# A change to a kernel

A Trainium2 kernel in raw Bass. Each change is traced through the code before it is run; then its result is given, and at the end why.

## The inputs

From the reference program:

~~~python
D_MODEL = 1024
BATCH = 1
SEQ = 256
DEPTH = 2
NORM_EPS = 1e-6
ROPE_THETA = 500000.0
A_HEADS = 4
A_HEAD_DIM = 64
A_WIDTH = A_HEADS * A_HEAD_DIM
A_DECAY_LORA = 64
A_ICLR_LORA = 64
A_GATE_LORA = 160
A_GN_EPS = 64e-5
A_SIZES = (A_WIDTH, A_WIDTH, A_WIDTH, A_DECAY_LORA, A_ICLR_LORA, A_GATE_LORA)
A_PROJ = sum(A_SIZES)
B_HEADS = 4
B_HEAD_DIM = 64
B_WIDTH = B_HEADS * B_HEAD_DIM
B_ROT_DIM = B_HEAD_DIM // 4
B_PATTERNS = ((128, 1), (512, 4), (2048, 16))
B_BLOCK = 128
B_PROJ = 3 * B_WIDTH
C_HEADS = 4
C_NOPE_DIM = 128
C_ROPE_DIM = 64
C_V_DIM = 128
C_Q_LORA = 256
C_KV_LORA = 128
C_WIDTH = C_HEADS * C_V_DIM
C_Q_BLOCK = 128
C_PROJ = C_Q_LORA + C_KV_LORA + C_ROPE_DIM
MIX_WIDTH = A_WIDTH + B_WIDTH + C_WIDTH
P_TOTAL = A_PROJ + B_PROJ + C_PROJ
D_FF = ((8 * D_MODEL + 767) // 768) * 256
HEAD_DIM = 64
MEM_HEADS = 4
MEM_WIDTH = MEM_HEADS * HEAD_DIM
SB_HEADS = (D_MODEL - MEM_WIDTH) // (2 * HEAD_DIM)
MOBA_HEADS = SB_HEADS
SB_WIDTH = SB_HEADS * HEAD_DIM
def setup_inputs(seed=0):
    out = dict(first_inputs(seed))
    for name, value in second_inputs(seed + 1).items():
        if name != "x":
            out[name + "_2"] = value
    return out
def setup_inputs(seed=0):
    import zlib
    import numpy as np
    out = dict(_drawn_inputs(seed))
    spreads = {}
    factors = {'attn_norm_g': 2.669,
     'a_decay_up': 5.286,
     'a_k_k': 7.391,
     'a_k_a': 5.259,
     'a_ln_w': 6.452,
     'a_ln_b': 5.55,
     'c_q_norm_g': 8.0,
     'c_kv_norm_g': 8.0,
     'final_norm_g': 2.668,
     'norm_g_2': 5.115,
     'mem_norm_g_2': 8.0,
     'final_norm_g_2': 2.797}
    for name, (base, spread) in spreads.items():
        noise = np.random.default_rng([zlib.crc32(name.encode()), seed]).standard_normal(out[name].shape)
        drawn = base * np.exp(spread * noise) if base else spread * noise
        out[name] = __import__('jax').numpy.asarray(drawn.astype(out[name].dtype))
    for name, factor in factors.items():
        out[name] = (out[name] * factor).astype(out[name].dtype)
    return out
~~~

## The kernel

This version passes the check below. Parts that the changes do not touch are left out, as marked.

~~~python
import math
from contextlib import ExitStack
import numpy as np
import concourse.bass as bass
from concourse import mybir
fp32 = mybir.dt.float32
f32r = mybir.dt.float32r
i32 = mybir.dt.int32
ALU = mybir.AluOpType
ACT = mybir.ActivationFunctionType
AX = mybir.AxisListType
T, D, DEPTH, P = 256, 1024, 2, 128
NT = T // P
KT = D // P
# ... lines 15 to 17 left out
HD = 64
AW = 256
# ... lines 20 to 27 left out
T_WA, T_XG, T_K, T_R, T_V, T_MISC, T_CKV, T_CQ, T_BQ, T_BK = 0, 1, 2, 4, 6, 8, 9, 10, 12, 14
N_PT = 16
# ... lines 30 to 35 left out
Q_G, Q_MU, Q_W0, Q_A0, Q_KK, Q_KA, Q_RK, Q_LW, Q_LB, Q_CQ, Q_CKV, Q_GF = 0, 8, 17, 19, 21, 23, 25, 27, 29, 31, 33, 34
N_PRM = 42
# ... lines 38 to 40 left out
    at = 0
# ... lines 42 to 53 left out
        array, at, w = CONSTS[name]
# ... lines 55 to 107 left out
    ch = p % HD
# ... lines 109 to 116 left out
class Chain:
    def __init__(self, eng, sem, own):
        self.eng, self.sem, self.own, self.count = eng, sem, own, {}
    def post(self, ins, name=None):
        name = name or self.own
        self.count[name] = self.count.get(name, 0) + 1
        ins.then_inc(self.sem(name), 1)
    def sync(self, name=None):
        name = name or self.own
        self.eng.wait_ge(self.sem(name), self.count[name])
    def __call__(self, ins, name=None):
        self.post(ins, name)
        self.sync(name)
# ... lines 130 to 157 left out
def two(ap):
    return ap.rearrange("p (j t) -> p j t", j=2)
def row_of(dram, layer, *index):
    return dram[(bass.ds(layer, 1), *index)].rearrange("a p n -> p (a n)")
class Kernel:
# ... lines 163 to 167 left out
        self.HI = self.sb("act_hi", [P, KT, T], f32r)
        self.LO = self.sb("act_lo", [P, KT, T], f32r)
        self.SS = self.sb("norm_ss", [P, 2 * NT])
        self.RS = self.sb("norm_rs", [P, 2 * NT])
        self.cst_sb = {"both": self.sb("consts_both", [P, WIDTH["both"]])}
        self.banks = [ctx.enter_context(nc.psum_tensor(f"bank{i}", [P, 512], fp32)) for i in range(8)]
    def sb(self, name, shape, dt=fp32, c=None):
        return (c or self.ctx).enter_context(self.nc.sbuf_tensor(name, shape, dt))
    def sem(self, name):
        if name not in self.sems:
            self.sems[name] = self.ctx.enter_context(self.nc.semaphore(name))
        return self.sems[name]
    def cst(self, name):
        array, at, w = CONSTS[name]
        return self.cst_sb[array][:, at:at + w]
# ... lines 183 to 195 left out
    def norm_scale(self, dve, ch, tag, src, xn, n=0):
        V, RS = self.nc.vector, self.RS[:, n:n + NT]
# ... lines 198 to 225 left out
    def mm_channel(self, st, i, bank, HI, LO):
        TE = self.nc.tensor
# ... lines 228 to 235 left out
    def mm_token(self, st, i, outs, ks, HI, LO, first, final):
        TE = self.nc.tensor
# ... lines 238 to 250 left out
class Attention:
# ... lines 252 to 266 left out
    def softmax_max(self, dve, ch, g, kt, scale, bias):
        V, nh = self.K.nc.vector, self.groups[g]
        for t in range(NT):
            n, i = kt[t], nh // 2
            dve.wait_ge(self.K.sem("scores"), NT * g + t + 1)
            for b in range(2):
                src = self.K.banks[(6 if t == 0 else 4) + b][:, 0:i * n].rearrange("p (i n) -> p i n", i=i)
                dst = self.PR[:, t, b:nh:2, 0:n]
                if bias is None:
                    ch.post(V.tensor_scalar(dst, src, scale, None, ALU.mult))
                else:
                    row = bias[t].rearrange("p (i n) -> p i n", i=1).to_broadcast([P, i, n])
                    ch.post(V.scalar_tensor_tensor(dst, src, scale, row, ALU.mult, ALU.add))
            ch.sync()
            V.tensor_reduce(self.NM[:, t, 0:nh], self.PR[:, t, 0:nh, 0:n], AX.X, ALU.max,
                            negate=True).then_inc(self.K.sem("maxes"), 1)
    def softmax_exp(self, act, g, kt):
        for t in range(NT):
            act.wait_ge(self.K.sem("maxes"), NT * g + t + 1)
            for x in range(self.groups[g]):
                pr = self.PR[:, t, x, 0:kt[t]]
                last = self.K.nc.scalar.activation(pr, pr, ACT.Exp, bias=self.NM[:, t, x:x + 1],
                                                   accum_out=self.SU[:, t, x:x + 1])
            last.then_inc(self.K.sem("exps"), 1)
    def softmax_div(self, dve, ch, g, kt):
        V, nh = self.K.nc.vector, self.groups[g]
        for t in range(NT):
            dve.wait_ge(self.K.sem("exps"), NT * g + t + 1)
            ch(V.reciprocal(self.SU[:, t, 0:nh], self.SU[:, t, 0:nh]))
            for x in range(nh):
                pr = self.PR[:, t, x, 0:kt[t]]
                last = V.tensor_scalar(pr, pr, self.SU[:, t, x:x + 1], None, ALU.mult)
            last.then_inc(self.K.sem("probs"), 1)
    def transpose(self, pe, g, kt):
        full = kt[0] == T
        for x in range(self.groups[g]):
            if x == 0:
                pe.wait_ge(self.K.sem("probs"), NT * (g + 1))
            for s in range(NT):
                for t in range(NT):
                    if s * P < kt[t]:
                        at = s * T + (t * P if s == 0 or full else 0)
                        last = self.K.nc.tensor.transpose(
                            self.K.banks[4 + x][:, at:at + P], self.PR[:, t, x, s * P:(s + 1) * P],
                            self.K.cst("ident"))
            last.then_inc(self.K.sem("probs_T"), 1)
    def copy_T(self, act, g, kt):
        w = kt[0] + kt[1]
        for x in range(self.groups[g]):
            act.wait_ge(self.K.sem("probs_T"), self.before(g) + x + 1)
            self.K.nc.scalar.activation(self.PRT[:, x, 0:w], self.K.banks[4 + x][:, 0:w],
                                        ACT.Copy).then_inc(self.K.sem("probs_T_sb"), 1)
    def values(self, pe, g, kt, value, out):
# ... lines 320 to 326 left out
        last.then_inc(self.K.sem("values"), 1)
def block_setup(K):
    nc, io, sem, RT = K.nc, K.io, K.sem, K.RT
    V = nc.vector
    with ExitStack() as c:
# ... lines 332 to 334 left out
        with nc.Block() as block:
            @block.sync
            def _(sp):
                sp.dma_start(K.cst_sb["both"][:, :], io["consts_both"]).then_inc(sem("consts_in"), 16)
# ... lines 339 to 343 left out
            def _(dve):
                ch = Chain(dve, sem, "dve_step")
# ... lines 346 to 366 left out
            def _(act):
                act.wait_ge(sem("angles"), 2)
                act.wait_ge(sem("consts_in"), 16)
                nc.scalar.activation(RT[:, :, :], RT[:, :, :], ACT.Sin, bias=K.cst("zero")).then_inc(sem("tables"), 1)
                act.wait_ge(sem("tables"), 1)
        K.clear()
def block_mix1(K, layer):
    nc, io, sem, cst, banks = K.nc, K.io, K.sem, K.cst, K.banks
    V, S, TE, G = nc.vector, nc.scalar, nc.tensor, nc.gpsimd
    HI, LO, RT = K.HI, K.LO, K.RT
    with ExitStack() as c:
# ... lines 378 to 380 left out
        PRM = K.sb("prm", [P, N_PRM], c=c)
        SML = K.sb("small_w", [P, N_SMALL], c=c)
        UP = SML[:, 0:768].rearrange("p (a c) -> p a c", a=3)
        WUQ = SML[:, 768:2304].rearrange("p (k c) -> p k c", k=2)
        WUKV = SML[:, 2304:3328]
        PJ = K.sb("proj", [P, N_PT, T], c=c)
        DV = K.sb("dil_v", [P, NT, 256], c=c)
        at = Attention(K, c, "1", [4, 4])
        DS = K.sb("shift_diff", [P, 2, T], c=c)
        OMKA = K.sb("one_minus_ka", [P, 2], c=c)
        RW = K.sb("rwkv_bufs", [P, 13, 512], c=c)
        flat = lambda i: RW[:, i, :]
        TH, SX = two(flat(0)), two(flat(1))
        SG, AA, GG = two(flat(2)), two(flat(3)), two(flat(4))
        LDT = flat(0)
        ECE = RW[:, 5:7, :].rearrange("p i (t e c) -> p i t e c", t=2, e=2)
        EN = two(flat(1))
        KK, K2, T1, T2 = two(flat(7)), two(flat(8)), two(flat(2)), two(flat(0))
# ... lines 399 to 401 left out
        YA, YB = two(flat(7)), two(flat(8))
# ... lines 403 to 411 left out
        FR = K.sb("decay_logs", [P, 2, 2, 4], c=c)
        FX = K.sb("decay_between", [P, 3, 2], c=c)
        QK = K.sb("roped", [P, 4, T], c=c)
# ... lines 415 to 421 stand in the diff
        R1, R2 = K.sb("rope_a", [P, 2, T], c=c), K.sb("rope_b", [P, 2, T], c=c)
        XN = GM[:, :, :, :].rearrange("p u e c -> p (u e c)")[:, 0:NT * D].rearrange("p (t d) -> p t d", t=NT)
        prm = lambda q, i=0: PRM[:, q + i:q + i + 1]
        unit = lambda t, h: 4 * t + h
        def rope(src, rot, f, dst, ch, name):
            ch.post(V.tensor_tensor(R1[:, :, :], src, RT[:, 2 * f:2 * f + 1, :].to_broadcast([P, 2, T]), ALU.mult))
            ch(V.tensor_tensor(R2[:, :, :], two(rot), RT[:, 2 * f + 1:2 * f + 2, :].to_broadcast([P, 2, T]), ALU.mult))
            ch(V.tensor_tensor(dst, R1[:, :, :], R2[:, :, :], ALU.add), name)
        def token_mix(dve, ch, q):
# ... lines 431 to 433 left out
            ch.post(V.tensor_tensor(DS[:, 0:n, 1:T], PJ[:, a:a + n, 0:T - 1], PJ[:, a:a + n, 1:T], ALU.subtract))
            ch(V.tensor_scalar(DS[:, 0:n, 0:1], PJ[:, a:a + n, 0:1], -1.0, None, ALU.mult))
            for x, t in enumerate(tiles):
# ... lines 437 to 483 stand in the diff
                for h in range(4):
# ... lines 485 to 487 left out
                    rhs = AR[b, i, t, :, :]
# ... lines 489 to 500 stand in the diff
                    if lv == 0:
# ... lines 502 to 504 left out
                    for x in range(4):
                        u = 4 * t + x
# ... lines 507 to 512 stand in the diff
                        u, col = 4 * t + x, slice(x * P, (x + 1) * P)
# ... lines 514 to 517 left out
            for n, (src, bank) in enumerate(((PJ[:, T_V:T_V + 2, :], 1), (KD, 3), (BD, 1))):
                if n == 2:
                    pe.wait_ge(sem("tokens"), 1)
                for t in range(NT):
                    for i in range(2):
# ... lines 523 to 528 stand in the diff
            for j in range(NJ):
# ... lines 530 to 534 left out
                for i in range(2):
                    TE.matmul(banks[0][rows, i * P:(i + 1) * P], AR[:, i, t, 0, tok], cur[:, i, :],
                              start=True, stop=False)
                    for h in (2 * i, 2 * i + 1):
# ... lines 539 to 544 stand in the diff
                                     RSB[:, h * HD:(h + 1) * HD], start=True, stop=True)
# ... lines 546 to 554 left out
                for i in range(2):
                    col = slice(i * T + j * CL, i * T + (j + 1) * CL)
                    TE.matmul(banks[3][:, col], cur[:, i, :], AR[:, i, t, 1, tok], start=True, stop=False)
                    for h in (2 * i, 2 * i + 1):
# ... lines 559 to 561 left out
                        last = TE.matmul(o, USB[:, t, h * HD:(h + 1) * HD], GM[:, unit(t, h), 3, tok],
                                         start=False, stop=True)
# ... lines 564 to 612 stand in the diff
                if j == 0:
                    act.wait_ge(sem("zeroed"), 4)
# ... lines 615 to 645 stand in the diff
                                   ALU.add), "fx_sum")
            dve.wait_ge(sem("decays"), 4)
# ... lines 648 to 653 left out
            dve.wait_ge(sem("rk_sum"), 1)
# ... lines 655 to 659 left out
            for u in range(8):
                dve.wait_ge(sem("grams"), u + 1)
# ... lines 662 to 671 stand in the diff
                g = slice(4 * t, 4 * t + 4)
                dve.wait_ge(sem("inv_prod"), n + 1)
                if n < 8:
                    ch(V.tensor_tensor(XI[:, g, :], XI[:, g, :], banks[2 * t + 1][:, :].rearrange("p (u c) -> p u c", u=4),
# ... lines 676 to 681 stand in the diff
                dve.wait_ge(sem("delta"), j + 1)
                ch(V.tensor_tensor(STM[:, :, :], banks[2][:, 0:256].rearrange("p (i c) -> p i c", i=2),
                                   cst("blk").rearrange("p (a c) -> p a c", a=1).to_broadcast([P, 2, P]), ALU.mult))
                ch(V.tensor_tensor(STM[:, :, :], STM[:, :, :], STB[j % 2][:, :, :], ALU.add))
                for i in range(2):
# ... lines 687 to 695 stand in the diff
            for i in range(2):
                ch.post(V.tensor_scalar(YA[:, i, :], YA[:, i, :], prm(Q_LW, i), prm(Q_LB, i), ALU.mult, ALU.add))
            ch.sync()
            ch(V.tensor_tensor(YA[:, :, :], YA[:, :, :], BON[:, :, :], ALU.add))
# ... lines 700 to 706 stand in the diff
                    g = slice(4 * t, 4 * t + 4)
# ... lines 708 to 716 left out
            G.memset(USB, 0.0).then_inc(sem("zeroed"), 1)
# ... lines 718 to 756 stand in the diff
                        last = TE.matmul(banks[bank][:, j * T:(j + 1) * T],
                                         WUQ[:, k, (2 * n + j) * P:(2 * n + j + 1) * P], CN[:, 1 + k, :],
                                         start=(k == 0), stop=(k == 1))
                last.then_inc(sem("lat_out"), 1)
            for j in range(2):
# ... lines 762 to 778 stand in the diff
                tok = slice(t * P, (t + 1) * P)
# ... lines 780 to 818 stand in the diff
        with nc.Block() as block:
            @block.sync
            def _(sp):
                sp.dma_start(PRM[:, :], row_of(io["prm"], layer, slice(None), slice(None))).then_inc(sem("prm_in"), 16)
                st.load(sp, 0, row_of(io["w_mix1"], layer, 0, slice(None), slice(None)))
                st.load(sp, 1, row_of(io["w_mix1"], layer, 1, slice(None), slice(None)))
                sp.dma_start(K.cst_sb["first"][:, :], io["consts_first"]).then_inc(sem("consts_in"), 16)
                sp.dma_start(SML[:, :], row_of(io["small"], layer, slice(None), slice(None))).then_inc(sem("small_in"), 16)
# ... lines 827 to 829 left out
            def _(pe):
                K.norm_transpose(pe, "", XN)
                pe.wait_ge(sem("h_lo"), KT)
                for q in range(C_IN1):
# ... lines 834 to 836 left out
                    bank = banks[4 + q % 4]
                    if q < C_IN1 - 1:
# ... lines 839 to 849 stand in the diff
                    K.mm_token(st, C_IN1 + q, [[banks[2 * n + t][:, :]] for t in range(NT)],
# ... lines 851 to 856 stand in the diff
                act.wait_ge(sem("prm_in"), 16)
                K.norm_hi(act, "", PRM[:, Q_G:Q_G + KT], HI)
                for q in range(C_IN1):
                    act.wait_ge(st.chunk_used, q + 1)
# ... lines 861 to 869 stand in the diff
            def _(dve):
                ch = Chain(dve, sem, "dve_step")
# ... lines 872 to 875 left out
                K.norm_lo(dve, "", PRM[:, Q_G:Q_G + KT], HI, LO)
                for q in range(C_IN1):
# ... lines 878 to 887 stand in the diff
# ... lines 888 to 892 left out
            def _(pool):
                pool.wait_ge(sem("consts_in"), 16)
                rwkv_pool(pool)
        K.clear()
def block_ffn(K, layer):
    nc, io, sem, cst, banks = K.nc, K.io, K.sem, K.cst, K.banks
    V, S, TE = nc.vector, nc.scalar, nc.tensor
    HI, LO = K.HI, K.LO
    with ExitStack() as c:
# ... lines 902 to 931 left out
        def load(sp):
            sp.dma_start(GF[:, :], row_of(io["prm"], layer, slice(None), slice(Q_GF, Q_GF + KT))).then_inc(sem("g_in"), 16)
            for i in range(N):
                st.load(sp, i, row_of(io["w_ffn"], layer, i, slice(None), slice(None)))
        with nc.Block() as block:
            @block.sync
            def _(sp):
# ... lines 939 to 963 left out
            def hi_T(act, b):
                for q in range(FBLOCKS[b] // T):
                    n = 2 * b + q
                    act.wait_ge(sem("gated_T"), n + 1)
                    S.activation(GHI[:, 4 * b + 2 * q:4 * b + 2 * q + 2, :], two(banks[6 + q][:, :]),
                                 ACT.Copy).then_inc(sem("gated_hi"), 1)
            def lo_T(dve, b):
                for q in range(FBLOCKS[b] // T):
                    dve.wait_ge(sem("gated_hi"), 2 * b + q + 1)
                    k = slice(4 * b + 2 * q, 4 * b + 2 * q + 2)
                    V.tensor_tensor(GLO[:, k, :], two(banks[6 + q][:, :]), GHI[:, k, :].bitcast(fp32),
                                    ALU.subtract).then_inc(sem("gated_lo"), 1)
# ... lines 976 to 993 left out
                                                 bias=cst("zero")).then_inc(sem("gate_used"), 1)
# ... lines 995 to 1036 left out
    nc, sem, X = K.nc, K.sem, K.X
# ... lines 1038 to 1060 left out
def block_mix2(K, layer):
    nc, io, sem, cst, banks = K.nc, K.io, K.sem, K.cst, K.banks
    V, S, TE, G = nc.vector, nc.scalar, nc.tensor, nc.gpsimd
    HI, LO = K.HI, K.LO
# ... lines 1065 to 1070 left out
        PRM = K.sb("prm2", [P, 2 * KT], c=c)
# ... lines 1072 to 1077 left out
        PJ = K.sb("proj2", [P, N_PT2, T], c=c)
        PV = K.sb("proj2_v", [P, 3, NT, 256], c=c)
        at = Attention(K, c, "2", [4, 2, 4])
# ... lines 1081 to 1116 left out
            ch = Chain(act, sem, "act_step")
# ... lines 1118 to 1127 left out
                S.activation(LL[:, h, :], LL[:, h, :], ACT.Exp, bias=cst("zero")).then_inc(sem("sb_w"), 1)
# ... lines 1129 to 1155 left out
                          start=True, stop=True).then_inc(sem("turned"), 1)
            pe.wait_ge(sem("roped"), 3)
# ... lines 1158 to 1176 left out
                dve.wait_ge(sem("turned"), i + 1)
# ... lines 1178 to 1181 left out
                ch(V.tensor_tensor(src, R1[:, :, :], R2[:, :, :], ALU.add), "roped")
# ... lines 1183 to 1186 left out
                dve.wait_ge(sem("values"), g + 1)
# ... lines 1188 to 1226 left out
                pe.wait_ge(sem("consts_in"), 16)
# ... lines 1228 to 1252 left out
                             bias=cst("zero")).then_inc(sem("gates"), 1)
# ... lines 1254 to 1270 left out
                dve.wait_ge(sem("consts_in"), 16)
# ... lines 1272 to 1282 left out
                pool.wait_ge(sem("consts_in"), 16)
# ... lines 1284 to 1300 left out
    layers, k, _ = w.shape
# ... lines 1302 to 1325 left out
    parts, at = [], 0
# ... lines 1327 to 1337 left out
    prm = [a["attn_norm_g"], mu, a["a_w0"], a["a_a0"], a["a_k_k"], a["a_k_a"], a["a_r_k"].reshape(DEPTH, AW),
           a["a_ln_w"], a["a_ln_b"], a["c_q_norm_g"], a["c_kv_norm_g"], a["ffn_norm_g"]]
# ... lines 1340 to 1378 left out
~~~

## The check

Each version is built for the chip and then run in the instruction-level simulator with its race detector on. The run must end, and the outputs must be finite and agree with the reference within bounds. A version can fail by a data race, a semaphore race, a deadlock, NaN or inf, wrong values, a read of memory that it has not written, or a refusal by the build. The simulator fills memory that was never written with NaN and refuses most reads of bytes that still belong to an earlier tile.

## Change 1, to the kernel above

~~~diff
--- before.py
+++ after.py
@@ -415,7 +415,7 @@
         CN = QK[:, 0:3, :]
         CQN = PJ[:, T_K:T_K + 4, :]
         CKN = PJ[:, T_BQ:T_BQ + 4, :]
-        CQR = PJ[:, T_V:T_V + 2, :]
+        CQR = PJ[:, T_CQ:T_CQ + 2, :]
         CKR = PJ[:, T_WA:T_WA + 2, :]
         CV = K.sb("lat_v", [P, NT, 512], c=c)
         SQ = CV[:, :, :].rearrange("p t c -> p (t c)")[:, 0:768].rearrange("p (j t) -> p j t", j=3)
@@ -437,47 +437,52 @@
                 ch.post(V.scalar_tensor_tensor(PJ[:, t, :], DS[:, x, :], prm(Q_MU, t), PJ[:, t, :],
                                                ALU.mult, ALU.add), "mixed")
             ch.sync("mixed")
-        def rwkv_pe(pe):
-            pe.wait_ge(sem("small_in"), 16)
-            pe.wait_ge(sem("lora_in"), 1)
-            for i in range(2):
-                last = TE.matmul(banks[0][:, i * T:(i + 1) * T], UP[0:64, 0, i * P:(i + 1) * P],
-                                 TH[0:64, 0, :], start=True, stop=True)
-            last.then_inc(sem("lora_out"), 1)
-            for i in range(2):
-                last = TE.matmul(banks[1][:, i * T:(i + 1) * T], UP[64:128, 0, i * P:(i + 1) * P],
-                                 PJ[64:128, T_WA, :], start=True, stop=True)
-            last.then_inc(sem("lora_out"), 1)
-            pe.wait_ge(sem("xg_sig"), 2)
-            for i in range(2):
-                for s in range(2):
-                    last = TE.matmul(banks[2][:, i * T:(i + 1) * T], UP[:, 1 + s, i * P:(i + 1) * P],
-                                     SX[:, s, :], start=(s == 0), stop=(s == 1))
-            last.then_inc(sem("lora_out"), 1)
-            pe.wait_ge(sem("sigmoids"), 2)
-            for t in range(NT):
+        def rwkv_pe_prep(pe, q):
+            if q == 5:
+                pe.wait_ge(sem("small_in"), 16)
+                pe.wait_ge(sem("lora_in"), 1)
                 for i in range(2):
-                    last = TE.transpose(banks[3][:, (2 * t + i) * P:(2 * t + i + 1) * P],
-                                        SG[:, i, t * P:(t + 1) * P], cst("ident"))
-            last.then_inc(sem("z_T"), 1)
-            pe.wait_ge(sem("sigmoids"), 4)
-            pe.wait_ge(sem("gate_out"), 1)
-            pe.wait_ge(sem("z_T_sb"), 1)
-            for i in range(2):
+                    last = TE.matmul(banks[0][:, i * T:(i + 1) * T], UP[0:64, 0, i * P:(i + 1) * P],
+                                     TH[0:64, 0, :], start=True, stop=True)
+                last.then_inc(sem("lora_out"), 1)
+                for i in range(2):
+                    last = TE.matmul(banks[1][:, i * T:(i + 1) * T], UP[64:128, 0, i * P:(i + 1) * P],
+                                     PJ[64:128, T_WA, :], start=True, stop=True)
+                last.then_inc(sem("lora_out"), 1)
+                pe.wait_ge(sem("xg_sig"), 2)
+                for i in range(2):
+                    for s in range(2):
+                        last = TE.matmul(banks[2][:, i * T:(i + 1) * T], UP[:, 1 + s, i * P:(i + 1) * P],
+                                         SX[:, s, :], start=(s == 0), stop=(s == 1))
+                last.then_inc(sem("lora_out"), 1)
+            if q == 6:
+                pe.wait_ge(sem("sigmoids"), 2)
                 for t in range(NT):
-                    w = LDT[:, (2 * t + i) * P:(2 * t + i + 1) * P]
-                    last = TE.matmul(banks[i][:, t * T:(t + 1) * T], w, cst("cum"), start=True, stop=True)
-                last.then_inc(sem("decay_sums"), 1)
-            for i in range(2):
-                for t in range(NT):
-                    w = LDT[:, (2 * t + i) * P:(2 * t + i + 1) * P]
-                    last = TE.matmul(banks[2][:, (2 * i + t) * 4:(2 * i + t + 1) * 4], w, cst("cumf"),
-                                     start=True, stop=True)
-            last.then_inc(sem("chunk_sums"), 1)
-            pe.wait_ge(sem("kk_sq"), 1)
-            TE.matmul(banks[3][:, :], cst("blk"), T1[:, :, :], start=True, stop=True).then_inc(sem("kk_ss"), 1)
-            pe.wait_ge(sem("rk"), 2)
-            TE.matmul(banks[3][:, :], cst("blk"), T1[:, :, :], start=True, stop=True).then_inc(sem("rk_sum"), 1)
+                    for i in range(2):
+                        last = TE.transpose(banks[3][:, (2 * t + i) * P:(2 * t + i + 1) * P],
+                                            SG[:, i, t * P:(t + 1) * P], cst("ident"))
+                last.then_inc(sem("z_T"), 1)
+            if q == 7:
+                pe.wait_ge(sem("sigmoids"), 4)
+                pe.wait_ge(sem("gate_out"), 1)
+                pe.wait_ge(sem("z_T_sb"), 1)
+                for i in range(2):
+                    for t in range(NT):
+                        w = LDT[:, (2 * t + i) * P:(2 * t + i + 1) * P]
+                        last = TE.matmul(banks[i][:, t * T:(t + 1) * T], w, cst("cum"), start=True, stop=True)
+                    last.then_inc(sem("decay_sums"), 1)
+                for i in range(2):
+                    for t in range(NT):
+                        w = LDT[:, (2 * t + i) * P:(2 * t + i + 1) * P]
+                        last = TE.matmul(banks[2][:, (2 * i + t) * 4:(2 * i + t + 1) * 4], w, cst("cumf"),
+                                         start=True, stop=True)
+                last.then_inc(sem("chunk_sums"), 1)
+                pe.wait_ge(sem("kk_sq"), 1)
+                TE.matmul(banks[3][:, :], cst("blk"), T1[:, :, :], start=True, stop=True).then_inc(sem("kk_ss"), 1)
+            if q == 8:
+                pe.wait_ge(sem("rk"), 2)
+                TE.matmul(banks[3][:, :], cst("blk"), T1[:, :, :], start=True, stop=True).then_inc(sem("rk_sum"), 1)
+        def rwkv_pe(pe, beside):
             pe.wait_ge(sem("decay_logs"), 1)
             pe.wait_ge(sem("bonus"), 1)
             for t in range(NT):
@@ -489,12 +494,14 @@
                     TE.matmul(banks[h][:, 0:256], KD[b, i, t * P:(t + 1) * P], rhs, start=True, stop=True)
                     TE.matmul(banks[h][:, 256:512], BD[b, i, t * P:(t + 1) * P], rhs,
                               start=True, stop=True).then_inc(sem("grams"), 1)
+            next(beside, None)
             for t in range(NT):
                 pe.wait_ge(sem("inv_y0"), t + 1)
                 pe.wait_ge(sem("grams_sb"), 8)
                 for x in range(4):
                     last = TE.transpose(banks[2 * t][:, x * P:(x + 1) * P], YI[:, 4 * t + x, :], cst("ident"))
                 last.then_inc(sem("x_T"), 1)
+            next(beside, None)
             for lv in range(5):
                 for t in range(NT):
                     pe.wait_ge(sem("inv_n"), 2 * lv + t + 1)
@@ -507,6 +514,7 @@
                         last = TE.matmul(banks[2 * t][:, x * P:(x + 1) * P], NI[:, u, :], XI[:, u, :],
                                          start=True, stop=True)
                     last.then_inc(sem("t_prod"), 1)
+                next(beside, None)
                 for t in range(NT):
                     pe.wait_ge(sem("inv_t"), 2 * lv + t + 1)
                     for x in range(4):
@@ -523,6 +531,7 @@
                         last = TE.transpose(banks[bank][:, (2 * t + i) * P:(2 * t + i + 1) * P],
                                             src[:, i, t * P:(t + 1) * P], cst("ident"))
                 last.then_inc(sem("tokens_T"), 1)
+            next(beside, None)
             pe.wait_ge(sem("tokens"), 3)
             pe.wait_ge(sem("zeroed"), 4)
             pe.wait_ge(sem("inv_y"), 10)
@@ -539,6 +548,7 @@
                         last = TE.matmul(banks[0][rows, h * HD:(h + 1) * HD], GM[:, unit(t, h), 0, tok],
                                          VT[:, t, h * HD:(h + 1) * HD], start=False, stop=(h % 2 == 1))
                 last.then_inc(sem("rhs_sum"), 1)
+                next(beside, None)
                 pe.wait_ge(sem("rhs"), j + 1)
                 for h in range(4):
                     last = TE.matmul(banks[1][rows, h * HD:(h + 1) * HD], YI[:, unit(t, h), tok],
@@ -564,49 +574,60 @@
                 last.then_inc(sem("y_sum"), 1)
             pe.wait_ge(sem("y"), 1)
             TE.matmul(banks[0][:, :], cst("blk"), YA[:, :, :], start=True, stop=True).then_inc(sem("y_mean"), 1)
+            next(beside, None)
             pe.wait_ge(sem("y_sq"), 1)
             TE.matmul(banks[1][:, :], cst("blk"), YB[:, :, :], start=True, stop=True).then_inc(sem("y_var"), 1)
-        def rwkv_act(act):
-            ch = Chain(act, sem, "act_step")
-            act.wait_ge(sem("mixed"), 9)
-            ch.post(S.activation(TH[0:64, 0, :], PJ[0:64, T_WA, :], ACT.Tanh, bias=cst("zero")[0:64, :]), "lora_in")
-            ch.post(S.activation(SX[:, 0, :], PJ[:, T_XG, :], ACT.Sigmoid, bias=cst("zero")), "xg_sig")
-            ch.post(S.activation(SX[:, 1, :], PJ[:, T_MISC, :], ACT.Sigmoid, bias=cst("zero")), "xg_sig")
-            for n, dst in enumerate((SG, AA)):
-                act.wait_ge(sem("lora_out"), n + 1)
+        def rwkv_act_prep(act, ch, q):
+            if q == 4:
+                act.wait_ge(sem("mixed"), 9)
+                act.wait_ge(sem("consts_in"), 16)
+                ch.post(S.activation(TH[0:64, 0, :], PJ[0:64, T_WA, :], ACT.Tanh, bias=cst("zero")[0:64, :]), "lora_in")
+                ch.post(S.activation(SX[:, 0, :], PJ[:, T_XG, :], ACT.Sigmoid, bias=cst("zero")), "xg_sig")
+                ch.post(S.activation(SX[:, 1, :], PJ[:, T_MISC, :], ACT.Sigmoid, bias=cst("zero")), "xg_sig")
+            if q == 5:
+                for n, dst in enumerate((SG, AA)):
+                    act.wait_ge(sem("lora_out"), n + 1)
+                    for i in range(2):
+                        ch.post(S.activation(dst[:, i, :], banks[n][:, i * T:(i + 1) * T], ACT.Sigmoid,
+                                             bias=prm((Q_W0, Q_A0)[n], i)), "sigmoids")
+                act.wait_ge(sem("lora_out"), 3)
+                ch.post(S.activation(GG[:, :, :], two(banks[2][:, :]), ACT.Copy), "gate_out")
+            if q == 6:
+                act.wait_ge(sem("z_T"), 1)
+                ch.post(S.activation(LDT, banks[3][:, :], ACT.Copy), "z_T_sb")
+            if q == 7:
                 for i in range(2):
-                    ch.post(S.activation(dst[:, i, :], banks[n][:, i * T:(i + 1) * T], ACT.Sigmoid,
-                                         bias=prm((Q_W0, Q_A0)[n], i)), "sigmoids")
-            act.wait_ge(sem("lora_out"), 3)
-            ch.post(S.activation(GG[:, :, :], two(banks[2][:, :]), ACT.Copy), "gate_out")
-            act.wait_ge(sem("z_T"), 1)
-            ch.post(S.activation(LDT, banks[3][:, :], ACT.Copy), "z_T_sb")
-            for i in range(2):
-                act.wait_ge(sem("decay_sums"), i + 1)
-                bank = banks[i][:, :].rearrange("p (t e c) -> p t e c", t=2, e=2)
-                ch.post(S.activation(ECE[:, i, :, :, :], bank, ACT.Exp, bias=cst("zero")), "decays")
-                ch.post(S.activation(EN[:, i, :].rearrange("p (t c) -> p t c", t=2), bank[:, :, 0, :],
-                                     ACT.Exp, scale=-1.0, bias=cst("zero")), "decays")
-            act.wait_ge(sem("chunk_sums"), 1)
-            ch.post(S.activation(FR[:, :, :, :], banks[2][:, 0:16].rearrange("p (i t f) -> p i t f", i=2, t=2),
-                                 ACT.Copy), "decay_logs")
-            act.wait_ge(sem("kk_ss"), 1)
-            ch.post(S.activation(T2[:, :, :], two(banks[3][:, :]), ACT.Sqrt, bias=cst("zero")), "kk_norm")
+                    act.wait_ge(sem("decay_sums"), i + 1)
+                    bank = banks[i][:, :].rearrange("p (t e c) -> p t e c", t=2, e=2)
+                    ch.post(S.activation(ECE[:, i, :, :, :], bank, ACT.Exp, bias=cst("zero")), "decays")
+                    ch.post(S.activation(EN[:, i, :].rearrange("p (t c) -> p t c", t=2), bank[:, :, 0, :],
+                                         ACT.Exp, scale=-1.0, bias=cst("zero")), "decays")
+                act.wait_ge(sem("chunk_sums"), 1)
+                ch.post(S.activation(FR[:, :, :, :], banks[2][:, 0:16].rearrange("p (i t f) -> p i t f", i=2, t=2),
+                                     ACT.Copy), "decay_logs")
+                act.wait_ge(sem("kk_ss"), 1)
+                ch.post(S.activation(T2[:, :, :], two(banks[3][:, :]), ACT.Sqrt, bias=cst("zero")), "kk_norm")
+        def rwkv_act(act, ch, beside):
             act.wait_ge(sem("fx_sum"), 3)
             ch.post(S.activation(FX[:, :, :], FX[:, :, :], ACT.Exp, bias=cst("zero")), "fx")
+            next(beside, None)
             for t in range(NT):
                 act.wait_ge(sem("x_T"), t + 1)
                 ch.post(S.activation(XI[:, 4 * t:4 * t + 4, :], banks[2 * t][:, :].rearrange("p (u c) -> p u c", u=4),
                                      ACT.Copy), "inv_x0")
+            next(beside, None)
             for n in range(10):
                 t = n % 2
                 act.wait_ge(sem("t_prod"), n + 1)
                 ch.post(S.activation(TI[:, 4 * t:4 * t + 4, :], banks[2 * t][:, :].rearrange("p (u c) -> p u c", u=4),
                                      ACT.Copy), "inv_t")
+                if t == 1:
+                    next(beside, None)
             act.wait_ge(sem("t_prod"), 10)
             for n, (dst, bank) in enumerate(((VT, 1), (KTT, 3), (BTT, 1))):
                 act.wait_ge(sem("tokens_T"), n + 1)
                 ch.post(S.activation(dst, two(banks[bank][:, :]), ACT.Copy), "tokens")
+            next(beside, None)
             for j in range(NJ):
                 t, rows = j // 2, slice(64 * (j % 2), 64 * (j % 2) + 64)
                 act.wait_ge(sem("rhs_sum"), j + 1)
@@ -615,31 +636,40 @@
                 ch.post(S.activation(RSB[rows, :], banks[0][rows, 0:256], ACT.Copy), "rhs")
                 act.wait_ge(sem("u_sum"), j + 1)
                 ch.post(S.activation(USB[rows, t, :], banks[1][rows, 0:256], ACT.Copy, scale=-1.0), "u")
+                next(beside, None)
             act.wait_ge(sem("y_sum"), NJ)
             ch.post(S.activation(YA[:, :, :], two(banks[3][:, :]), ACT.Copy), "y")
+            next(beside, None)
+        def rwkv_act_end(act, ch):
             act.wait_ge(sem("y_var"), 1)
             ch.post(S.activation(YB[:, :, :], two(banks[1][:, :]), ACT.Sqrt, scale=1.0 / HD, bias=cst("gn_eps")), "y_std")
             act.wait_ge(sem("ya_out"), 1)
             ch.post(S.activation(HI[:, 0:2, :], YA[:, :, :], ACT.Copy), "ya_hi")
-        def rwkv_dve(dve, ch):
-            ch(V.tensor_scalar(OMKA[:, :], PRM[:, Q_KA:Q_KA + 2], -1.0, 1.0, ALU.mult, ALU.add))
-            for i in range(2):
-                ch.post(V.tensor_scalar(KK[:, i, :], PJ[:, T_K + i, :], prm(Q_KK, i), None, ALU.mult))
-            ch.sync()
-            dve.wait_ge(sem("z_T"), 1)
-            ch(V.tensor_tensor(T1[:, :, :], KK[:, :, :], KK[:, :, :], ALU.mult), "kk_sq")
-            dve.wait_ge(sem("kk_norm"), 1)
-            ch(V.tensor_scalar(T2[:, :, :], T2[:, :, :], 1e-12, None, ALU.max))
-            ch(V.reciprocal(T2[:, :, :], T2[:, :, :]))
-            ch(V.tensor_tensor(KK[:, :, :], KK[:, :, :], T2[:, :, :], ALU.mult))
-            dve.wait_ge(sem("sigmoids"), 4)
-            for i in range(2):
-                ch.post(V.tensor_scalar(T1[:, i, :], AA[:, i, :], prm(Q_KA, i), OMKA[:, i:i + 1], ALU.mult, ALU.add))
-            ch.sync()
-            ch(V.tensor_tensor(K2[:, :, :], PJ[:, T_K:T_K + 2, :], T1[:, :, :], ALU.mult))
-            for i in range(2):
-                ch.post(V.scalar_tensor_tensor(T1[:, i, :], PJ[:, T_R + i, :], prm(Q_RK, i), K2[:, i, :],
-                                               ALU.mult, ALU.mult), "rk")
+        def rwkv_dve_prep(dve, ch, q):
+            if q == 5:
+                dve.wait_ge(sem("consts_in"), 16)
+                ch(V.tensor_scalar(OMKA[:, :], PRM[:, Q_KA:Q_KA + 2], -1.0, 1.0, ALU.mult, ALU.add))
+                for i in range(2):
+                    ch.post(V.tensor_scalar(KK[:, i, :], PJ[:, T_K + i, :], prm(Q_KK, i), None, ALU.mult))
+                ch.sync()
+            if q == 6:
+                dve.wait_ge(sem("z_T"), 1)
+                ch(V.tensor_tensor(T1[:, :, :], KK[:, :, :], KK[:, :, :], ALU.mult), "kk_sq")
+            if q == 7:
+                dve.wait_ge(sem("kk_ss"), 1)
+                dve.wait_ge(sem("sigmoids"), 4)
+                for i in range(2):
+                    ch.post(V.tensor_scalar(T1[:, i, :], AA[:, i, :], prm(Q_KA, i), OMKA[:, i:i + 1], ALU.mult, ALU.add))
+                ch.sync()
+                ch(V.tensor_tensor(K2[:, :, :], PJ[:, T_K:T_K + 2, :], T1[:, :, :], ALU.mult))
+                for i in range(2):
+                    ch.post(V.scalar_tensor_tensor(T1[:, i, :], PJ[:, T_R + i, :], prm(Q_RK, i), K2[:, i, :],
+                                                   ALU.mult, ALU.mult), "rk")
+                dve.wait_ge(sem("kk_norm"), 1)
+                ch(V.tensor_scalar(T2[:, :, :], T2[:, :, :], 1e-12, None, ALU.max))
+                ch(V.reciprocal(T2[:, :, :], T2[:, :, :]))
+                ch(V.tensor_tensor(KK[:, :, :], KK[:, :, :], T2[:, :, :], ALU.mult))
+        def rwkv_dve(dve, ch, beside):
             dve.wait_ge(sem("decay_logs"), 1)
             for j in range(3):
                 ch(V.tensor_tensor(FX[:, j, :], FR[:, :, j // 2, 2 + j % 2], FR[:, :, (j + 1) // 2, (j + 1) % 2],
@@ -662,10 +692,12 @@
                 ch.post(V.tensor_tensor(GM[:, u, :, :].rearrange("p (a e) c -> p a (e c)", a=2), two(banks[u % 4][:, :]),
                                         mask, ALU.mult), "grams_sb")
             ch.sync("grams_sb")
+            next(beside, None)
             for t in range(NT):
                 g = slice(4 * t, 4 * t + 4)
                 ch(V.tensor_tensor(YI[:, g, :], GM[:, g, 2, :], bc4(cst("lev")[:, 0:P]), ALU.mult))
                 ch(V.tensor_tensor(YI[:, g, :], bc4(cst("ident")), YI[:, g, :], ALU.subtract), "inv_y0")
+            next(beside, None)
             dve.wait_ge(sem("inv_x0"), 2)
             for n in range(10):
                 t = n % 2
@@ -676,6 +708,9 @@
                                        ALU.subtract))
                 ch(V.tensor_tensor(YI[:, g, :], YI[:, g, :], banks[2 * t][:, :].rearrange("p (u c) -> p u c", u=4),
                                    ALU.subtract), "inv_y")
+                if t == 1:
+                    next(beside, None)
+            next(beside, None)
             dve.wait_ge(sem("fx"), 1)
             dve.wait_ge(sem("zeroed"), 4)
             for j in range(NJ - 1):
@@ -687,9 +722,12 @@
                     ch.post(V.tensor_scalar(STB[(j + 1) % 2][:, i, :], STM[:, i, :], FX[:, j, i:i + 1], None,
                                             ALU.mult), "state")
                 ch.sync("state")
+                next(beside, None)
+            next(beside, None)
             dve.wait_ge(sem("y_mean"), 1)
             ch(V.scalar_tensor_tensor(YA[:, :, :], two(banks[0][:, :]), -1.0 / HD, YA[:, :, :], ALU.mult, ALU.add))
             ch(V.tensor_tensor(YB[:, :, :], YA[:, :, :], YA[:, :, :], ALU.mult), "y_sq")
+            next(beside, None)
             dve.wait_ge(sem("y_std"), 1)
             ch(V.reciprocal(YB[:, :, :], YB[:, :, :]))
             ch(V.tensor_tensor(YA[:, :, :], YA[:, :, :], YB[:, :, :], ALU.mult))
@@ -700,7 +738,7 @@
             dve.wait_ge(sem("gate_out"), 1)
             ch(V.tensor_tensor(YA[:, :, :], YA[:, :, :], GG[:, :, :], ALU.mult), "ya_out")
             dve.wait_ge(sem("ya_hi"), 1)
-            ch(V.tensor_tensor(LO[:, 0:2, :], YA[:, :, :], HI[:, 0:2, :].bitcast(fp32), ALU.subtract), "mix_lo")
+            ch(V.tensor_tensor(LO[:, 0:2, :], YA[:, :, :], HI[:, 0:2, :].bitcast(fp32), ALU.subtract), "ya_lo")
         def rwkv_pool(pool):
             for lv in range(5):
                 for t in range(NT):
@@ -718,39 +756,30 @@
             G.memset(STB[1], 0.0).then_inc(sem("zeroed"), 1)
         bc4 = lambda ap: ap.rearrange("p (u c) -> p u c", u=1).to_broadcast([P, 4, P])
         DIL_KT, DIL_BIAS = [P, T], [cst("dil")[:, 0:P], cst("dil")[:, P:P + T]]
-        def dilated_pe(pe):
+        LAT_KT, LAT_BIAS = [P, T], [cst("causal")[:, P:T], cst("causal")]
+        LAT_SCALE = (128 + 64) ** -0.5
+        def attention_pe(pe):
             pe.wait_ge(sem("projected"), C_IN1)
             for n, a in enumerate((T_BQ, T_BK)):
                 TE.matmul(banks[4 + n][:, :], cst("rotb"), PJ[:, a:a + 2, :], start=True, stop=True).then_inc(sem("turned"), 1)
+            yield
             pe.wait_ge(sem("roped"), 2)
             rows = lambda x: slice(64 * (x % 2), 64 * (x % 2) + 64)
             at.scores(0, DIL_KT, lambda o, x, t, n: TE.matmul(
                 o, QK[rows(x), x // 2, t * P:(t + 1) * P], QK[rows(x), 2 + x // 2, 0:n], start=True, stop=True))
+            yield
+            yield
             at.transpose(pe, 0, DIL_KT)
+            yield
             at.values(pe, 0, DIL_KT, lambda x, s: DV[:, s, x * HD:(x + 1) * HD],
                       lambda x: banks[4][rows(x), (x // 2) * T:(x // 2 + 1) * T])
-        def dilated_dve(dve, ch):
-            for n, a in enumerate((T_BQ, T_BK)):
-                dve.wait_ge(sem("turned"), n + 1)
-                rope(PJ[:, a:a + 2, :], banks[4 + n][:, :], 0, QK[:, 2 * n:2 * n + 2, :], ch, "roped")
-            at.softmax_max(dve, ch, 0, DIL_KT, HD ** -0.5, DIL_BIAS)
-            at.softmax_div(dve, ch, 0, DIL_KT)
-            dve.wait_ge(sem("yb_hi"), 1)
-            ch(V.tensor_tensor(LO[:, 2:4, :], two(banks[4][:, :]), HI[:, 2:4, :].bitcast(fp32), ALU.subtract), "mix_lo")
-        def dilated_act(act):
-            at.softmax_exp(act, 0, DIL_KT)
-            at.copy_T(act, 0, DIL_KT)
-            act.wait_ge(sem("values"), 1)
-            S.activation(HI[:, 2:4, :], two(banks[4][:, :]), ACT.Copy).then_inc(sem("yb_hi"), 1)
-        LAT_KT, LAT_BIAS = [P, T], [cst("causal")[:, P:T], cst("causal")]
-        LAT_SCALE = (128 + 64) ** -0.5
-        def latent_pe(pe):
+            yield
             pe.wait_ge(sem("lat_sq"), 1)
             TE.matmul(banks[5][:, 0:T], cst("ones"), SQ[:, 0, :], start=True, stop=True)
             TE.matmul(banks[5][:, T:2 * T], cst("ones"), SQ[:, 1, :], start=True, stop=False)
             TE.matmul(banks[5][:, T:2 * T], cst("ones"), SQ[:, 2, :], start=False, stop=True).then_inc(sem("lat_ss"), 1)
+            yield
             pe.wait_ge(sem("lat_norm"), 3)
-            pe.wait_ge(sem("mix_lo"), 2)
             for n, bank in enumerate((6, 7, 4)):
                 for j in range(2):
                     for k in range(2):
@@ -762,17 +791,22 @@
                 last = TE.matmul(banks[5][:, j * T:(j + 1) * T], cst("dup")[:, j * P:(j + 1) * P],
                                  PJ[:, T_MISC, :], start=True, stop=True)
             last.then_inc(sem("lat_out"), 1)
+            yield
             for n in range(2):
+                pe.wait_ge(sem("lat_sb"), n + 1)
                 for j in range(2):
-                    last = TE.matmul(banks[n][:, j * T:(j + 1) * T], WUKV[:, (2 * n + j) * P:(2 * n + j + 1) * P],
+                    last = TE.matmul(banks[6 + n][:, j * T:(j + 1) * T], WUKV[:, (2 * n + j) * P:(2 * n + j + 1) * P],
                                      CN[:, 0, :], start=True, stop=True)
                 last.then_inc(sem("lat_out"), 1)
-            for t in range(NT):
-                TE.matmul(banks[2 + t][:, :], CN[:, 0, t * P:(t + 1) * P], WUKV[:, 512:1024],
-                          start=True, stop=True).then_inc(sem("lat_out"), 1)
             for n, src in enumerate((CQR, CKR)):
                 pe.wait_ge(sem("lat_sb"), 3 + n)
                 TE.matmul(banks[4 + n][:, :], cst("rotc"), src, start=True, stop=True).then_inc(sem("lat_turned"), 1)
+            yield
+            for t in range(NT):
+                pe.wait_ge(sem("lat_sb"), 5 + t)
+                TE.matmul(banks[6 + t][:, :], CN[:, 0, t * P:(t + 1) * P], WUKV[:, 512:1024],
+                          start=True, stop=True).then_inc(sem("lat_out"), 1)
+            yield
             pe.wait_ge(sem("lat_roped"), 2)
             pe.wait_ge(sem("lat_sb"), 8)
             def score(o, x, t, n):
@@ -780,39 +814,75 @@
                 TE.matmul(o, CQN[:, x, tok], CKN[:, x, 0:n], start=True, stop=False)
                 return TE.matmul(o, CQR[:, x // 2, tok], CKR[:, x % 2, 0:n], start=False, stop=True)
             at.scores(1, LAT_KT, score)
+            yield
+            yield
             at.transpose(pe, 1, LAT_KT)
+            yield
             at.values(pe, 1, LAT_KT, lambda x, s: CV[:, s, x * P:(x + 1) * P],
                       lambda x: banks[4 + x // 2][:, (x % 2) * T:(x % 2 + 1) * T])
-        def latent_dve(dve, ch):
+        def attention_dve(dve, ch):
+            for n, a in enumerate((T_BQ, T_BK)):
+                dve.wait_ge(sem("turned"), n + 1)
+                rope(PJ[:, a:a + 2, :], banks[4 + n][:, :], 0, QK[:, 2 * n:2 * n + 2, :], ch, "roped")
+            yield
+            at.softmax_max(dve, ch, 0, DIL_KT, HD ** -0.5, DIL_BIAS)
+            yield
+            at.softmax_div(dve, ch, 0, DIL_KT)
+            yield
+            yield
+            dve.wait_ge(sem("yb_hi"), 1)
+            ch(V.tensor_tensor(LO[:, 2:4, :], two(banks[4][:, :]), HI[:, 2:4, :].bitcast(fp32), ALU.subtract), "yb_lo")
             ch(V.tensor_tensor(SQ, PJ[:, T_CKV:T_CKV + 3, :], PJ[:, T_CKV:T_CKV + 3, :], ALU.mult), "lat_sq")
+            yield
             dve.wait_ge(sem("lat_rms"), 2)
             ch(V.reciprocal(R1[:, :, :], R1[:, :, :]))
             for j, q in enumerate((Q_CKV, Q_CQ, Q_CQ + 1)):
                 ch.post(V.scalar_tensor_tensor(CN[:, j, :], PJ[:, T_CKV + j, :], prm(q), R1[:, min(j, 1), :],
                                                ALU.mult, ALU.mult), "lat_norm")
+            yield
+            yield
             for n, src in enumerate((CQR, CKR)):
                 dve.wait_ge(sem("lat_turned"), n + 1)
                 rope(src, banks[4 + n][:, :], 1, src, ch, "lat_roped")
+            yield
+            yield
             at.softmax_max(dve, ch, 1, LAT_KT, LAT_SCALE, LAT_BIAS)
+            yield
             at.softmax_div(dve, ch, 1, LAT_KT)
+            yield
+            yield
             for i in range(2):
                 dve.wait_ge(sem("yc_hi"), i + 1)
                 ch(V.tensor_tensor(LO[:, 4 + 2 * i:6 + 2 * i, :], two(banks[4 + i][:, :]),
-                                   HI[:, 4 + 2 * i:6 + 2 * i, :].bitcast(fp32), ALU.subtract), "mix_lo")
-        def latent_act(act):
+                                   HI[:, 4 + 2 * i:6 + 2 * i, :].bitcast(fp32), ALU.subtract), "yc_lo")
+        def attention_act(act):
+            yield
+            yield
+            at.softmax_exp(act, 0, DIL_KT)
+            yield
+            at.copy_T(act, 0, DIL_KT)
+            yield
+            act.wait_ge(sem("values"), 1)
+            S.activation(HI[:, 2:4, :], two(banks[4][:, :]), ACT.Copy).then_inc(sem("yb_hi"), 1)
+            yield
             act.wait_ge(sem("lat_ss"), 1)
             for j, n in ((0, 128), (1, 256)):
                 S.activation(R1[:, j, :], banks[5][:, j * T:(j + 1) * T], ACT.Sqrt, scale=1.0 / n,
                              bias=cst("eps")).then_inc(sem("lat_rms"), 1)
-            act.wait_ge(sem("mix_lo"), 2)
-            for n, (dst, bank) in enumerate(((CQN[:, 0:2, :], 6), (CQN[:, 2:4, :], 7), (CQR, 4), (CKR, 5),
-                                             (CKN[:, 0:2, :], 0), (CKN[:, 2:4, :], 1),
-                                             (CV[:, 0, :], 2), (CV[:, 1, :], 3))):
+            yield
+            outs = ((CQN[:, 0:2, :], 6), (CQN[:, 2:4, :], 7), (CQR, 4), (CKR, 5),
+                    (CKN[:, 0:2, :], 6), (CKN[:, 2:4, :], 7), (CV[:, 0, :], 6), (CV[:, 1, :], 7))
+            for n, (dst, bank) in enumerate(outs):
                 act.wait_ge(sem("lat_out"), n + 1)
                 src = banks[bank][:, :] if n >= 6 else two(banks[bank][:, :])
                 S.activation(dst, src, ACT.Copy).then_inc(sem("lat_sb"), 1)
+                if n in (3, 5, 7):
+                    yield
+            yield
             at.softmax_exp(act, 1, LAT_KT)
+            yield
             at.copy_T(act, 1, LAT_KT)
+            yield
             act.wait_ge(sem("values"), 2)
             for i in range(2):
                 S.activation(HI[:, 4 + 2 * i:6 + 2 * i, :], two(banks[4 + i][:, :]), ACT.Copy).then_inc(sem("yc_hi"), 1)
@@ -839,11 +909,14 @@
                         K.mm_channel(st, q, bank, HI, LO)
                     else:
                         K.mm_token(st, q, [[bank[:, 0:256]], [bank[:, 256:512]]], range(KT), HI, LO, True, True)
-                pe.wait_ge(sem("consts_in"), 16)
-                rwkv_pe(pe)
-                dilated_pe(pe)
-                latent_pe(pe)
-                pe.wait_ge(sem("mix_lo"), 4)
+                    rwkv_pe_prep(pe, q)
+                beside = attention_pe(pe)
+                rwkv_pe(pe, beside)
+                for _ in beside:
+                    pass
+                pe.wait_ge(sem("yb_lo"), 1)
+                pe.wait_ge(sem("yc_lo"), 2)
+                pe.wait_ge(sem("ya_lo"), 1)
                 for q in range(C_OUT):
                     n, half_k = q // 2, q % 2
                     st.arrived(pe, C_IN1 + q)
@@ -851,6 +924,7 @@
                                range(4 * half_k, 4 * half_k + 4), HI, LO, half_k == 0, half_k == 1)
             @block.scalar
             def _(act):
+                ch = Chain(act, sem, "act_step")
                 K.norm_squares(act, "", K.X, XN)
                 st.split_hi(act, 0)
                 st.split_hi(act, 1)
@@ -861,9 +935,12 @@
                     dst = PJ[:, 2 * q:2 * q + 2, :] if q < C_IN1 - 1 else DV[:, :, :]
                     S.activation(dst, two(banks[4 + q % 4][:, :]), ACT.Copy).then_inc(sem("projected"), 1)
                     st.split_hi(act, q + 2)
-                rwkv_act(act)
-                dilated_act(act)
-                latent_act(act)
+                    rwkv_act_prep(act, ch, q)
+                beside = attention_act(act)
+                rwkv_act(act, ch, beside)
+                for _ in beside:
+                    pass
+                rwkv_act_end(act, ch)
                 for q in range(C_IN1 + 2, N):
                     st.split_hi(act, q)
             @block.vector
@@ -878,10 +955,11 @@
                     if q <= T_MISC // 2:
                         token_mix(dve, ch, q)
                     st.split_lo(dve, q + 2)
-                dve.wait_ge(sem("consts_in"), 16)
-                rwkv_dve(dve, ch)
-                dilated_dve(dve, ch)
-                latent_dve(dve, ch)
+                    rwkv_dve_prep(dve, ch, q)
+                beside = attention_dve(dve, ch)
+                rwkv_dve(dve, ch, beside)
+                for _ in beside:
+                    pass
                 for q in range(C_IN1 + 2, N):
                     st.split_lo(dve, q)
                 for n in range(2):
~~~

### Trace

1. The diff in order, without judgement.
 - `CQR` moves from PJ tiles 6-7 (`T_V`) to tiles 10-11 (`T_CQ`).
 - `rwkv_pe`, `rwkv_act` and `rwkv_dve` lose their opening parts to `_prep(…, q)` functions called in the projection loop at q = 4..8. These touch RW slots 0-8, banks 0-3, and `lora_*`, `sigmoids`, `z_T`, `decay_sums`, `kk_*`, `rk`.
 - In the DVE prep, the `T1`/`K2`/`rk` group now stands before the `kk_norm` wait.
 - `next(beside, None)` calls interleave attention generators using banks 4-7, QK, PJ, CV, R1, R2.
 - Latent outputs 4-7 move from banks 0-3 to banks 6, 7, 6, 7, with `lat_sb` waits.
 - `mix_lo` splits into `ya_lo`, `yb_lo`, `yc_lo`; the Activation tail moves to `rwkv_act_end`.

2. Is any CQR byte still needed when it is overwritten? The copy `(CQR, 4)` waits `lat_out` 3. PE posts that after `lat_norm` 3, and those instructions are the last printed readers of PJ tiles 9-11. V in tiles 6-7 now stays intact for the token transpose. CQN covers tiles 2-5 (K, R), and the same wait follows DVE's preparation of the gram operands, since `next` first runs after `grams_sb`. CKR covers tiles 0-1, whose LoRA readers finished. This closes at `pe.wait_ge(sem("lat_norm"), 3)`.

3. Prep, q = 4 and 5. Tiles 0-8 are mixed by q = 4, so `mixed` can reach 9. ACT calls `split_hi(6)` before waiting on it, so DVE is not held by that wait. ACT now waits `consts_in` before Tanh, and PE's `lora_in` wait follows it. PE at q = 5 writes banks 0, 1 and 2; ACT drains them at its q = 5, with `sigmoids` 4 and `gate_out` 1. The constants are therefore ordered for PE too.

4. Prep, q = 6. PE waits `sigmoids` 2 and transposes SG into bank 3. ACT copies bank 3 to LDT (slot 0) after `z_T`. TH shares slot 0, but its PE read ended at `lora_out`. DVE waits `z_T`, then writes T1 over SG in slot 2. No overlap remains.

5. Prep, q = 7 on PE: `sigmoids` 4, `gate_out` 1 and `z_T_sb` 1 release banks 0, 1, 2 and 3. The decay products enter banks 0 and 1, the chunk sums bank 2. Then `kk_sq` 1 allows `TE.matmul(banks[3][:, :], cst("blk"), T1…)`, posting `kk_ss`. ACT then reads bank 3: `S.activation(T2[:, :, :], two(banks[3][:, :]), ACT.Sqrt…)`, posting `kk_norm`. Its write into slot 0 follows PE's LDT reads, because `kk_ss` is later in PE order and the Trainium skill's "TensorE: Matmul & The Clock Gate" says matmuls complete in program order.

6. DVE at q = 7 waits only `kk_ss` 1 and `sigmoids` 4 before overwriting T1. The PE read of T1 has finished by then. It forms K2 and posts `rk` twice; only afterwards comes `dve.wait_ge(sem("kk_norm"), 1)`. The new T1 values are ordered for their PE reader. What does `rk` say about bank 3? It proves that PE finished writing it, and nothing about ACT finishing its read.

7. PE at q = 8: `pe.wait_ge(sem("rk"), 2)` and then `TE.matmul(banks[3][:, :], cst("blk"), T1…)` posting `rk_sum`. Before the change, `rk` followed `kk_norm` in DVE order, so `rk` >= 2 implied that ACT had released bank 3. Is there another path now?
 - PE's printed waits at q = 7 end with `kk_sq`; there is none on `kk_norm`.
 - The q = 8 projection goes to bank 4. Its readiness lines 834-836 are left out. Chunk 8 is split at `split_hi(act, q + 2)` with q = 6, before ACT's q = 6 prep. A bank 4 reuse needs the q = 4 copy, also earlier than the Sqrt. Neither data need creates the missing edge.
 - DVE's `projected` waits, which end at q = 4, and its `split_lo(9)` depend on ACT actions placed before `rwkv_act_prep(act, ch, 7)`.
 - `decay_logs` precedes the Sqrt on ACT and is waited on by PE only after q = 8.
 So both the Sqrt read and the second bank 3 matmul follow `kk_ss`, with no printed edge between them. ACT may still be on its decay exponentials when DVE posts `rk`.

8. Does different arithmetic duration order them? The DVE group needs two scalings, one product and two fused products; ACT needs one Sqrt once its earlier work is done. ACT will often finish first, but duration is no semaphore. The write covers all 512 columns and 128 partitions of the very bank being read. The Trainium skill's "PSUM — Partial Sum Buffer" requires bank and quadrant guarding between engines and describes colliding reads as an error with wrong data. The suspicion becomes a write-after-read race.

9. Could the interleaving deadlock earlier? Prep comes before it. First attention trips: PE `next` 1 posts `turned`, DVE `next` 1 posts `roped`, PE `next` 2 posts scores after `x_T`, and DVE `next` 2 follows `inv_y0`. ACT `next` 3 supplies `exps` after `t_prod` 2, and DVE `next` 3 supplies `probs`. PE `next` 4 transposes at level 1, ACT `next` 4 copies, PE `next` 5 makes values.

10. Middle trips: ACT `next` 5 posts `yb_hi`, DVE `next` 5 posts `yb_lo` then `lat_sq`. PE, ACT and DVE `next` 6 make `lat_ss`, `lat_rms` and `lat_norm`. PE `next` 7 writes banks 6, 7, 4, 5; the bank 4 reader precedes `lat_norm` on DVE. ACT `next` 7 drains all four. PE `next` 8 reuses 6 and 7 after `lat_sb` 1 and 2, and 4 and 5 after 3 and 4. ACT `next` 8 drains 6 and 7; PE `next` 9 waits `lat_sb` 5 and 6.

11. Last trips, with the state loop at j = 0..3: ACT `next` 9 reaches `lat_sb` 8 after j = 0; PE `next` 10 scores at j = 1. DVE `next` 10 gives maxes, ACT `next` 11 exps at j = 2, DVE `next` 11 probs. PE `next` 12 transposes at j = 3, ACT `next` 12 copies, and PE `next` 13 makes values before `y_sq`. No circular wait appears. Final LO readiness is complete through `yb_lo` 1, `yc_lo` 2 and `ya_lo` 1.

12. The earliest fault is bank 3: ACT's `kk_norm` read against PE's `rk_sum` write, unordered because `rk` moved ahead of the `kk_norm` wait. The attention schedule and the CQR move close. A race report is forecast; the remaining doubt is the omitted readiness lines at 834-836 and whether the detector judges missing order or only overlap in simulated time.

Verdict before the run: it fails with a data race (chance of passing: 17 in 100).

### Result

The version failed with a data race.

~~~text
PsumBankConflict: PSUM bank conflict (core 0): PE WRITE(bank3) and the earlier Activation READ(bank3) both use PSUM bank 3, partitions 0-31, and nothing orders them: the earlier instruction is Activation instruction #45 and engine PE is only synchronized with Activation instructions through #39.
Prior Instruction I-1358 : ACT Activation wait:S[kk_ss]>=1 out=[dt.float32@rwkv_bufs_set:[[6656, 128], [1, 512]]] in=[dt.float32@bank3_set:[[512, 128], [1, 512]], dt.float32@consts_both_set+768:[[772, 128], [1, 1]], 1, 0] func=ActivationFunctionType.Sqrt  update:S[kk_norm]++1
Current Instruction I-761 :  PE Matmult wait:S[rk]>=2 out=[dt.float32@bank3_set:[[512, 128], [1, 512]]] in=[dt.float32@rwkv_bufs_set+1024:[[6656, 128], [1, 512]], dt.float32@consts_both_set+128:[[772, 128], [1, 128]]] start_tensor_calc=True stop_tensor_calc=True tile_size=(128, 128) tile_position=(0, 0)  update:S[rk_sum]++1
~~~

## Trying a fix

Step 7 found this fault. PE's I-761 waits only `rk` >= 2 before writing bank 3, while Activation instruction #45, I-1358, reads it and posts `kk_norm`; PE is synchronized only through #39. A direct `kk_norm` wait on PE restores the edge and keeps the new DVE order.

~~~diff
--- before.py
+++ after.py
@@ -482,4 +482,5 @@
             if q == 8:
                 pe.wait_ge(sem("rk"), 2)
+                pe.wait_ge(sem("kk_norm"), 1)
                 TE.matmul(banks[3][:, :], cst("blk"), T1[:, :, :], start=True, stop=True).then_inc(sem("rk_sum"), 1)
         def rwkv_pe(pe, beside):
~~~

The Sqrt is the only post of `kk_norm`, so count 1 means its read of bank 3 has ended. It needs only work that PE issues by q = 7, so the wait at q = 8 should close no cycle. The later reuse of banks 0 to 3 still follows `decay_logs` and `bonus`. The remaining risk is a second fault in the interleaved attention schedule, where `at.scores` and other helpers have left-out lines. Chance of passing: 85 in 100.

The patched version passed the check.

The run confirms that the `kk_norm` wait on PE orders the reported pair, and no other fault showed; the patched version was not run on a chip. The patch cures the fault. It gives up only an overlap of the second bank 3 matmul with the Sqrt, which the shared bank forbids. Moving DVE's `kk_norm` wait back before the `rk` posts would also mend it, at the cost of the new DVE order.

## Why change 1 failed

The deciding rule is stated in the message, and the Trainium skill's "PSUM — Partial Sum Buffer" agrees: two engines on one bank and quadrant need semaphore ordering. Before the change, DVE's wait on `kk_norm` stood ahead of both `rk` posts and carried that order to PE.

A chip can be harmed too. An overlap raises `PSUM_COLLISION` and can give the reader wrong data, and a matmul finishing before the Sqrt starts would replace its input. Whether timing would expose either was not run.

The trace in hindsight. Steps 6 and 7 decided it, and both hold. The recount gives 13 `next` calls on each of PE, Activation and DVE, with four passes of the state loop on PE and Activation, as steps 9 to 11 use.

Step 7 left the readiness lines 834-836 open; the message settles them, since they brought PE no order past Activation #39. Step 12's doubt about missing order against simulated overlap is settled by "nothing orders them". The trace named no second fault, and the pass of the patched version supports its finding of no deadlock and its closing of the CQR move.

To carry over. When instructions that post a semaphore are moved ahead of a wait on the same engine, list every consumer of that semaphore and check whether it relied on the wait indirectly. Here PE's reuse of a PSUM bank needed Activation's `kk_norm` carried through DVE's `rk`.
